# A change to a kernel

A Trainium2 kernel in raw Bass. Each change is traced through the code before it is run; then its result is given, and at the end why.

## The inputs

From the reference program:

~~~python
D_MODEL = 1024
BATCH = 1
SEQ = 512
DEPTH = 1
HG_HEADS = 8
HG_DK = 128
HG_DV = 128
HG_CHUNK = 64
RET_HEADS = 4
RET_DK = 256
RET_DV = 512
RET_CHUNK = 128
ROPE_BASE = 10000.0
PEER_HEADS = 8
PEER_NKEYS = 128
PEER_N_EXPERTS = PEER_NKEYS * PEER_NKEYS
PEER_QDIM = 256
PEER_HALF = PEER_QDIM // 2
PEER_TOPK = 16
PEER_BLOCK = 128
NORM_EPS = 1e-6
IN_SIZES = (HG_HEADS * HG_DK, HG_HEADS * HG_DK, HG_HEADS * HG_DV, HG_HEADS * HG_DV,
            RET_HEADS * RET_DK, RET_HEADS * RET_DK, RET_HEADS * RET_DV, RET_HEADS * RET_DV,
            D_MODEL, D_MODEL)
IN_WIDTH = (2 * HG_HEADS * HG_DK + 2 * HG_HEADS * HG_DV + 2 * RET_HEADS * RET_DK
            + 2 * RET_HEADS * RET_DV + 2 * D_MODEL)
CHUNK = 64
Q_BLOCK = 128
MIX = D_MODEL
W_LRU = MIX // 2
LRU_BLOCKS = 8
LRU_BW = W_LRU // LRU_BLOCKS
LRU_C = 8.0
CONV_A = 4
SB_HEADS = 4
SB_DH = MIX // 4 // SB_HEADS
SB_W = SB_HEADS * SB_DH
DF_HEADS = 4
DF_DV = MIX // 4 // DF_HEADS
DF_DQK = DF_DV // 2
CONV_FF = 3
def setup_inputs(seed=0):
    out = dict(first_inputs(seed))
    for name, value in second_inputs(seed + 1).items():
        if name != "x":
            out[name + "_2"] = value
    return out
def setup_inputs(seed=0):
    import zlib
    import numpy as np
    out = dict(_drawn_inputs(seed))
    spreads = {}
    factors = {'hg_norm_w': 3.133,
     'norm1_g_2': 3.236,
     'conv_a_b_2': 8.264,
     'b_rgate_2': 35.489,
     'b_igate_2': 33.208,
     'lam_k1_2': 8.0,
     'subln_g_2': 28.252,
     'norm2_g_2': 11.278,
     'conv_ff_b_2': 23.251,
     'final_g_2': 22.973}
    for name, (base, spread) in spreads.items():
        noise = np.random.default_rng([zlib.crc32(name.encode()), seed]).standard_normal(out[name].shape)
        drawn = base * np.exp(spread * noise) if base else spread * noise
        out[name] = __import__('jax').numpy.asarray(drawn.astype(out[name].dtype))
    for name, factor in factors.items():
        out[name] = (out[name] * factor).astype(out[name].dtype)
    return out
~~~

## The kernel

This version passes the check below. Parts that the changes do not touch are left out, as marked.

~~~python
import numpy as np
import concourse.bass as bass
from concourse import mybir
F32 = mybir.dt.float32
F32R = mybir.dt.float32r
U32 = mybir.dt.uint32
ACT = mybir.ActivationFunctionType
ALU = mybir.AluOpType
AX = mybir.AxisListType
P = 128
D = 1024
T = 512
KT = D // P
TT = T // P
DB = TT - 1
DT = DB * P
EPS = 1e-6
HG_HEADS, HG_DK = 8, 128
RET_HEADS, RET_DK, RET_DV = 4, 256, 512
PEER_HEADS, TOPK, NKEYS = 8, 16, 128
CHOICES = PEER_HEADS * TOPK
# ... lines 22 to 36 stand in the diff
CHUNKS = CHOICES // CHUNK
HELD_ROWS = 4
LRU_TILES = 4
SB_HEADS, SB_DH = 4, 64
DF_HEADS, DF_DV, DF_DQK = 4, 64, 32
FF = 2816
FF_TILES = FF // P
PLAIN_BANK = (0, 1, 5, 6, 0, 1)
UP_RING = (0, 1, 5, 6)
LAM_INIT = 0.8 - 0.6 * float(np.exp(-0.3 * 0))
LEVELS = [0, 64, 32, 16, 8, 4, 2, 1]
VEC = {}
_at = 0
for _name, _n in (("norm_mix", 8), ("bounds", 16), ("hg_norm", 8), ("norm_ffn", 8), ("final", 8),
                  ("norm1", 8), ("conv_a_w", 16), ("conv_a_b", 4), ("b_r", 4), ("b_i", 4), ("lam", 4),
                  ("subln", 1), ("norm2", 8), ("conv_ff_w", 3 * 2 * FF_TILES), ("conv_ff_b", 2 * FF_TILES),
                  ("final2", 8), ("lam_qk", 128)):
    VEC[_name] = (_at, _n)
    _at += _n
N_VEC = _at
TAB = {}
_at = 0
for _name, _n in (("identity", 128), ("later", 128), ("earlier", 128), ("halves", 128), ("iota16", 16), ("iota128", 128),
                  ("cos", 512), ("sin", 512), ("decay", RET_HEADS * 512), ("scan_keep", 512), ("distance", 512), ("levels", 8 * 128)):
# ... lines 61 to 67 left out
RAW = 4
FIRST_SUMS = 5
def sums_of_unit(u):
    n = UNITS - 1 - FIRST_SUMS
    return range(max(u - FIRST_SUMS, 0) * CHOICES // n, min(max(u + 1 - FIRST_SUMS, 0) * CHOICES // n, CHOICES))
# ... lines 73 to 78 left out
    def due(self, sem, n=1, back=0):
        self.base[sem.name] = self.base.get(sem.name, 0) + n
        value = least = self.base[sem.name] - back
        for reg, deltas, first in self.loops:
            step = deltas.get(sem.name, 0)
            if step:
                value = value + reg * step
                least += step * first
        assert least >= 0 or isinstance(value, int), sem.name
        return max(value, 0) if isinstance(value, int) else value
    def once(self, body, *args):
        before = dict(self.base)
# ... lines 91 to 105 left out
def build(nc, x, weights, vectors, tables, keys, lru_gates, out):
    top = nc.sbuf_base + (-nc.sbuf_base) % 64
    limit = nc.sbuf_usable_end
    def place(name, shape, at, dtype=F32):
        size = int(np.prod(shape[1:])) * 4
        assert top + at + size <= limit, (name, top + at + size, limit)
        return nc.alloc_sbuf_tensor_at(name, shape, dtype, offset=top + at)
    KB = 1024
# ... lines 114 to 120 left out
    SMALL = 80 * KB
# ... lines 122 to 132 left out
    A0 = TAB0 + 4 * TAB["cos"][0]
# ... lines 134 to 161 left out
    rvh = place("ret_head_v", [P, TT, RET_DV], X0)
    decay = place("decay", [P, RET_HEADS, T], X0 + 8 * KB)
    oh_hi = place("o_hg_hi", [P, 8, T], A0, F32R)
    oh_lo = place("o_hg_lo", [P, 8, T], X0, F32R)
    ga = place("gate_a", [P, 8, T], A0 + 16 * KB)
    gb = place("gate_b", [P, 8, T], A0 + 32 * KB)
    or_hi = place("o_ret_hi", [P, TT, RET_HEADS, T], A0 + 48 * KB, F32R)
    or_lo = place("o_ret_lo", [P, 16, T], W0, F32R)
    m_hi = place("merged_hi", [P, 8, T], A0 + 16 * KB, F32R)
    m_lo = place("merged_lo", [P, 8, T], A0 + 32 * KB, F32R)
    act_out_s = place("act_out_stage", [P, 2, T], A0)
    scores = place("scores", [P, TT, 16, NKEYS], A0 + 24 * KB)
    sub_keys = place("sub_keys", [P, 16, NKEYS], A0 + 56 * KB)
    peer_q = place("peer_q", [P, 16, T], A0 + 64 * KB)
    cand = place("cand", [P, PEER_HEADS, CANDS], SMALL + 2 * KB)
    place_f = place("place_f", [P, 4, CHOICES], SMALL + 6 * KB)
    low_f = place("low_f", [P, CHOICES], SMALL + 8 * KB)
    pick = place("pick", [P, CHOICES, TOPK], SMALL + 2 * KB)
    S1 = A0 + 96 * KB
    top_s = place("top_s", [P, 16, TOPK], S1)
    top_u = place("top_u", [P, 16, TOPK], S1 + KB, U32)
    best_s = place("best_s", [P, PEER_HEADS, TOPK], S1 + 3 * KB)
    best_u = place("best_u", [P, CHOICES], S1 + 3 * KB + 512, U32)
# ... lines 185 to 191 stand in the diff
    g_in = place("gates_in", [P, 2 * AHEAD, DT], A0 + 24 * KB)
    expert_w = place("expert_w", [P, KEY_SLOTS, DT], A0 + 36 * KB)
    v_raw = place("v_raw", [P, RAW, 1024], 32 * KB)
    ew_hi = place("ew_hi", [P, KEY_SLOTS, T], A0 + 64 * KB, F32R)
    ew_lo = place("ew_lo", [P, KEY_SLOTS, T], A0 + 72 * KB, F32R)
    v_hi = place("v_hi", [P, 2, 1024], A0 + 4 * KB, F32R)
    v_lo = place("v_lo", [P, 2, 1024], A0 + 12 * KB, F32R)
    summed = place("token_sums", [P, 1024], A0 + 20 * KB)
    late_slots = [place(f"v_rows{4 + n}", [P, 1024], at * KB) for n, at in enumerate((48, 52, 56, 60))]
    row_slot = [place(f"v_rows{n}", [P, 1024], A0 + at * KB) for n, at in enumerate((44, 48, 52, 56))] + late_slots
    row_w = place("row_weights", [P, CHOICES], S1 + 3 * KB)
    v_row = place("v_row_of_choice", [P, CHOICES], S1 + 2 * KB, U32)
    act_row = place("act_of_choice", [P, CHOICES], S1 + 4 * KB, U32)
    row_act = place("row_acts", [P, CHOICES], S1 + 4 * KB + 512)
    in2 = place("in2", [P, 16, T], A0)
    val2 = place("val2", [P, TT, 512], A0 + 32 * KB)
    mix_hi = place("mix_hi", [P, 8, T], A0 + 40 * KB, F32R)
    mix_lo = place("mix_lo", [P, 8, T], A0 + 56 * KB, F32R)
    B0 = A0 + 72 * KB
    lru_w = place("lru_w", [P, 8, P], B0)
    lru_y = [place(f"lru_y{n}", [P, T], B0 + (4 + 2 * n) * KB) for n in range(LRU_TILES)]
    lru_r, lru_t, lru_a, lru_root_s = ([place(f"lru_{name}{n}", [P, T], B0 + (at + 2 * n) * KB) for n in range(2)]
                                       for name, at in (("r", 12), ("t", 26), ("a", 30), ("root", 34)))
# ... lines 215 to 242 left out
    gates = nc.dram_tensor("gates", (NKEYS, NKEYS, DT), F32, kind="Internal").ap()
# ... lines 244 to 250 left out
    rows_ready, row_summed, v_hi_ready = (sem(n) for n in ("rows_ready", "row_summed", "v_hi_ready"))
# ... lines 252 to 259 left out
    gates_cleared, out_done = (sem(n) for n in ("gates_cleared", "out_done"))
    gates_added = [sem(f"gates_added{n}") for n in range(DB)]
# ... lines 262 to 281 left out
    dve_step, consts_set, h_ready, bounds_shifted, f_done = (sem(n) for n in (
        "dve_step", "consts_set", "h_ready", "bounds_shifted", "f_done"))
# ... lines 284 to 321 left out
    CONV_BANK = (7, 6, 0, 1)
# ... lines 323 to 344 left out
    def _(sp):
# ... lines 346 to 351 left out
            def four(i):
                for s in range(RAW):
                    load(i * RAW + (first + s), s)
            c.repeat(n // RAW, four)
        def opening(i):
            for s in range(RAW):
                sp.dma_start(resid[:, 2 * s:2 * s + 2, :], x[:, 2 * s:2 * s + 2, :]).then_inc(x_part[s], 16)
                load(i * RAW + s, s)
        copies = iter([(g, half, pair) for g in range(NKEYS // GROUP) for half in range(2) for pair in range(GROUP // 2)])
        def copy_values():
            g, half, pair = next(copies)
            tile = weights[START["experts"] + g * (2 * GROUP) + GROUP + half * (GROUP // 2) + pair, :, :]
            key = g * GROUP + 2 * pair
            sp.dma_start(values[key:key + 2, :, half, :].rearrange("e p n -> p e n"),
                         tile.rearrange("p (e n) -> p e n", e=2)).then_inc(values_copied, 16)
        c.once(opening, 0)
        sp.dma_start(tab[:], tables[:, 0:TAB["cos"][0]]).then_inc(tab_in, 16)
        sp.dma_start(masks[:].rearrange("p l n -> p (l n)"), tables[:, TAB["levels"][0]:TAB["levels"][0] + len(LEVELS) * P]).then_inc(masks_keys_lru_in, 16)
        sp.dma_start(scan_keep[:], tables[:, TAB["scan_keep"][0]:TAB["scan_keep"][0] + T]).then_inc(masks_keys_lru_in, 16)
        early = [*range(RAW, START["w_hg"])]
        for name, n in (("rg", 16), ("w_hg", 8), ("w_ret", 16), ("w_out", 8), ("peer_q", 16)):
            early += range(START[name], START[name] + n)
        for n, tile in enumerate(early):
# ... lines 375 to 384 stand in the diff
        def first_layer(g):
            def four(i):
                for s in range(RAW):
                    load(g * (2 * GROUP) + (i * RAW + (START["experts"] + s)), s)
            c.repeat(GROUP // RAW, four)
        c.repeat(NKEYS // GROUP, first_layer)
        def load_unit(g, i, u, first):
            sp.wait_ge(weighted, c.due(weighted, 2, back=2 * AHEAD))
            for e in range(2):
                key, slot = i * (2 * AHEAD) + (g * GROUP + 2 * u + e), 2 * u + e
                sp.dma_start(act_in[:, slot, :], acts[bass.ds(key, 1), :, 0:DT].rearrange("a p n -> (a p) n")).then_inc(key_in[u], 16)
                sp.dma_start(g_in[:, slot, :], gates[bass.ds(key, 1), :, :].rearrange("a k t -> (a k) t")).then_inc(key_in[u], 16)
            if first and u >= AHEAD // 2:
                sp.wait_ge(tile_done, VALUES)
            sp.wait_ge(split_done, c.due(split_done, 2, back=RAW if first and u < AHEAD // 2 else 2 * AHEAD))
            for half in range(2):
                tile = i * AHEAD + (START["experts"] + g * (2 * GROUP) + GROUP + half * (GROUP // 2) + u)
                sp.dma_start(raw_slot(2 * u + half), weights[bass.ds(tile, 1), :, :].rearrange("a p n -> (a p) n")).then_inc(raw_loaded[u], 16)
        for n in range(DB):
            sp.wait_ge(gates_added[n], 16 * CHOICES)
        for g in range(NKEYS // GROUP):
            for p in range(2):
                sp.wait_ge(act_spilled[p], c.due(act_spilled[p], 16 * GROUP // 2))
# ... lines 408 to 427 left out
        sp.wait_ge(final_done, 4)
        store(2, 4)
        sp.wait_ge(last_by_pool, KT // 2 + 3)
        store(7, 8)
        sp.wait_ge(final_done, 5)
        store(4, 5)
        sp.wait_ge(out_done, 16 * 5)
    @block.gpsimd
    def _(pool):
        c = Count(pool, pool_passed)
        one_col = ones[:, 0:1]
        pool.wait_ge(consts_set, 2)
        def split(slot, held=2):
            pair = slot % 2
            pool.wait_ge(raw_loaded[slot], c.due(raw_loaded[slot], 16))
            pool.wait_ge(tile_done, c.due(tile_done, 1, back=held))
            nc.gpsimd.tensor_tensor(w_hi[:, pair, :], w_raw[:, slot, :], one_col.to_broadcast((P, 1024)), ALU.mult).then_inc(hi_split, 1)
            pool.wait_ge(hi_split, c.due(hi_split))
            nc.gpsimd.tensor_tensor(w_lo[:, pair, :], w_raw[:, slot, :], f32(w_hi[:, pair, :]), ALU.subtract).then_inc(split_done, 1)
            pool.wait_ge(split_done, c.due(split_done))
        def four(i):
            for s in range(RAW):
                split(s)
# ... lines 451 to 460 stand in the diff
        pool.wait_ge(gates_cleared, 16 * CLEARS)
        for n in range(DB):
            add_gates(n)
        value_rows = values.rearrange("e p half n -> (e p) (half n)")
        act_words = acts.rearrange("e p (t one) -> (e p t) one", one=1)
        def fetch_rows(j):
            if j >= ROW_SLOTS:
                pool.wait_ge(row_summed, j - j % 2 - ROW_SLOTS + 2)
            pool.indirect_dma_start(
                out=row_slot[j % ROW_SLOTS][:], out_offset=None, in_=value_rows,
# ... lines 471 to 482 stand in the diff
        for p in range(2):
            pool.wait_ge(act_spilled[p], 16 * NKEYS // 2)
        fetch_acts(0)
        for j in range(HELD_ROWS, CHUNK):
            fetch_rows(j)
        for n in range(1, CHUNKS):
            fetch_acts(n)
            for j in range(n * CHUNK, n * CHUNK + CHUNK):
                fetch_rows(j)
        for s in range(RAW):
            c.due(raw_loaded[s], 16 * 2 * NKEYS // RAW)
        c.due(tile_done, 2 * NKEYS)
        tile = START["experts"] + 2 * NKEYS
        pool.wait_ge(split_done, c.due(split_done, 2 * NKEYS))
        c.repeat((START["out_2"] - tile) // RAW, four)
        def held_split(p):
            slot = 2 + p
            hi, lo = w_held[p]
            pool.wait_ge(raw_loaded[slot], c.due(raw_loaded[slot], 16))
            c.due(tile_done)
            if p == 0:
                pool.wait_ge(sb_z_done, TT * SB_HEADS)
                pool.wait_ge(df_p_ready, TT * 3 + 2)
# ... lines 506 to 525 left out
        for j in range(0, KT, 2):
            pool.wait_ge(last_by_act, j + 2)
            nc.gpsimd.tensor_tensor(last_sq[:, j, :], last_sq[:, j, :], last_sq[:, j + 1, :], ALU.add).then_inc(last_by_pool, 1)
# ... lines 529 to 533 left out
    def _(pe):
# ... lines 535 to 642 left out
        pe.wait_ge(consts_set, 2)
# ... lines 644 to 650 left out
        def tile_part(p, acc, part):
            if part == 0:
                pe.wait_ge(acc_read_act, c.due(acc_read_act, 1, back=2))
                pe.wait_ge(split_done, c.due(split_done))
            for k in (2 * part, 2 * part + 1):
                col = slice(k * P, (k + 1) * P)
                ins = three(acc, w_hi[:, p, col], w_lo[:, p, col], h_hi[:, k, :], h_lo[:, k, :], k == 0, k == KT - 1)
            if part == 3:
# ... lines 659 to 767 left out
                    if k == KT - 1:
                        pe.wait_ge(merged, c.due(merged, 0))
                    col = slice(k * P, (k + 1) * P)
                    ins = three(bank[0][:], w_hi[:, 0, col], w_lo[:, 0, col], m_hi[:, k, :], m_lo[:, k, :], k == 0, k == KT - 1)
                ins.then_inc(tile_done, 1)
        pe.wait_ge(acc_read_dve, c.due(acc_read_dve, 0, back=1))
        fresh_fm(16, 4, 0, acc_read_act)
        settle()
        pe.wait_ge(masks_keys_lru_in, 48)
        for tt in range(TT):
            pe.wait_ge(score_read, c.due(score_read, 4, back=8))
            for n in range(16):
                ins = mm(score_bank(tt, n // 4)[:, n % 4 * P:n % 4 * P + P], peer_q[:, n, tt * P:tt * P + P], sub_keys[:, n, :],
                         start=n % 4 == 0, stop=n % 4 == 3)
            ins.then_inc(score_done, 1)
        pe.wait_ge(score_read, c.due(score_read, 0, back=4))
        def first_layer(i):
            for n in range(RAW):
                hi, lo = value_slot(n)
                pe.wait_ge(acc_read_act, c.due(acc_read_act, 1, back=2))
                pe.wait_ge(split_done, c.due(split_done))
                for k in range(KT):
                    col = slice(k * P, (k + 1) * P)
                    ins = three(bank[n % 2][:], hi[:, col], lo[:, col], h_hi[:, k, :], h_lo[:, k, :], k == 0, k == KT - 1)
# ... lines 792 to 798 stand in the diff
        def second_layer(first, last):
            for q in range(2):
                for half in range(2):
                    pe.wait_ge(split_done, c.due(split_done))
                    hi, lo = value_slot(q * 2 + half)
                    ends = last and q == 1
                    for e in range(2):
                        if half == 0:
                            pe.wait_ge(ew_ready, c.due(ew_ready))
                        for m in range(4):
                            if first and q == half == e == 0 and m == 1:
                                pe.wait_ge(acc_read_act, c.due(acc_read_act, 0))
                            col = slice(e * 512 + m * P, e * 512 + m * P + P)
                            ins = three(bank[half * 4 + m][:, 0:DT], hi[:, col], lo[:, col],
                                        ew_hi[:, q * 2 + e, 0:DT], ew_lo[:, q * 2 + e, 0:DT],
                                        first and q == 0 and e == 0, ends and e == 1)
                            if ends and half == e == 1:
                                ins = turn_sums(4 + m)
                                if m < 3:
                                    ins.then_inc(bank_summed, 1)
                    if ends and half == 0:
                        pe.wait_ge(row_summed, CHOICES)
                        for m in range(4):
# ... lines 822 to 919 left out
        def late_part(n, parts):
            acc = bank[4 if n == 1 else 5]
            for part in parts:
                if part == 0:
# ... lines 924 to 928 left out
                for k in (2 * part, 2 * part + 1):
# ... lines 930 to 932 left out
                if part == 3:
                    ins.then_inc(tile_done, 1)
        def filler(h, first, end):
            for part in range(first, end):
                late_part(3 + 3 * h + part // 4, (part % 4,))
# ... lines 938 to 1086 left out
        pe.wait_ge(acc_read_dve, c.due(acc_read_dve, 0, back=1))
# ... lines 1088 to 1101 left out
        pe.wait_ge(ff_ready, c.due(ff_ready, 0, back=1))
        pe.wait_ge(acc_read_act, c.due(acc_read_act, 0))
        pe.wait_ge(acc_read_dve, c.due(acc_read_dve, 0, back=2))
# ... lines 1105 to 1126 left out
    def _(act):
# ... lines 1128 to 1171 left out
        act.wait_ge(consts_set, 1)
# ... lines 1173 to 1197 left out
        def far_decays(i, e):
# ... lines 1199 to 1203 left out
            for n, (j, bias) in enumerate(((1, None), (2, total[1]), (3, skip[:]), (2, None), (3, total[2]), (3, None))):
                extra = {} if bias is None else {"bias": bias}
# ... lines 1206 to 1243 left out
        for tt in range(TT):
# ... lines 1245 to 1343 left out
        for tt in range(TT):
# ... lines 1345 to 1358 left out
        for key in range(NKEYS - 2):
# ... lines 1360 to 1362 left out
            if key % CHOICE_TILES == SHARES_AT and key // CHOICE_TILES < TT:
# ... lines 1364 to 1369 left out
        def key_hi(key):
            act.wait_ge(weighted, key + 1)
            fn(ew_hi[:, key % KEY_SLOTS, 0:DT], expert_w[:, key % KEY_SLOTS, :], ACT.Copy).then_inc(ew_hi_ready, 1)
# ... lines 1373 to 1415 left out
        act.wait_ge(plain_read, c.due(plain_read, 6, back=2))
# ... lines 1417 to 1591 left out
    def _(dve):
        c = Count(dve, dve_passed)
        ve = nc.vector
# ... lines 1595 to 1597 left out
        def pair(hi, lo, value, done):
            ve.tensor_copy(hi, value).then_inc(dve_step, 1)
            dve.wait_ge(dve_step, c.due(dve_step))
            tt_(lo, value, f32(hi), ALU.subtract).then_inc(done, 1)
            dve.wait_ge(done, c.due(done))
        def square_added(k, slot=0, at=2):
            dve.wait_ge(sq_staged, c.due(sq_staged))
            if k:
                tt_(sq[:, slot, :], sq[:, slot, :], bank[at + k % 2][:], ALU.add).then_inc(sq_added, 1)
# ... lines 1607 to 1618 left out
                tt_(where(u), bank[PLAIN_BANK[u]][:], rstd[:], ALU.mult).then_inc(plain_read, 1)
            def scale(k):
                stt(bank[2 + k % 3][:], resid[:, k, :], gain(k), bank[7][:], ALU.mult, ALU.mult).then_inc(norm_scaled, 1)
            for u in range(plain - 2):
                evict(u)
            if between:
                between()
            dve.wait_ge(rstd_spread, c.due(rstd_spread))
            for k in range(3):
                scale(k)
            evict(plain - 2)
            dve.wait_ge(h_ready, c.due(h_ready, KT))
            for k in range(KT):
                dve.wait_ge(norm_hi, c.due(norm_hi))
                tt_(h_lo[:, k, :], bank[2 + k % 3][:], f32(h_hi[:, k, :]), ALU.subtract).then_inc(h_ready, 1)
                dve.wait_ge(h_ready, c.due(h_ready))
                if k + 3 < KT:
                    scale(k + 3)
                if k == 3:
                    evict(plain - 1)
            dve.wait_ge(norm_scaled, c.due(norm_scaled, KT))
            dve.wait_ge(plain_read, c.due(plain_read, plain))
        ve.memset(eps[:], EPS).then_inc(consts_set, 1)
# ... lines 1642 to 1647 stand in the diff
        dve.wait_ge(dve_step, c.due(dve_step))
        tt_(tiny[:, 0:8], b0, tiny[:, 16:24], ALU.subtract).then_inc(dve_step, 1)
        dve.wait_ge(dve_step, c.due(dve_step))
        tt_(tiny[:, 8:16], b1, tiny[:, 16:24], ALU.subtract).then_inc(bounds_shifted, 1)
        dve.wait_ge(bounds_shifted, c.due(bounds_shifted))
        for k in range(KT):
            plain_low(k, v("norm_mix", k))
            square_added(k)
        tt_(gains[:, 8:16], v("final", 0, 8), v("final", 0, 8), ALU.mult).then_inc(dve_step, 1)
        dve.wait_ge(dve_step, c.due(dve_step))
        ts(gains[:, 8:16], gains[:, 8:16], EPS, None, ALU.add).then_inc(gains_ready, 1)
        ve.memset(gains[:, 16:17], EPS * EPS).then_inc(gains_ready, 1)
        tt_(gains[:, 0:8], v("final", 0, 8), v("norm1", 0, 8), ALU.mult).then_inc(dve_step, 1)
        dve.wait_ge(dve_step, c.due(dve_step))
        normed_parts(lambda k: v("norm_mix", k), 4, lambda u: hk[:, u, :])
        dve.wait_ge(tab_in, c.due(tab_in, 16))
        dve.wait_ge(bounds_exp, c.due(bounds_exp))
        tt_(tiny[:, 16:24], tiny[:, 0:8], tiny[:, 8:16], ALU.add).then_inc(dve_step, 1)
        dve.wait_ge(dve_step, c.due(dve_step))
        ve.reciprocal(tiny[:, 16:24], tiny[:, 16:24]).then_inc(dve_step, 1)
        dve.wait_ge(dve_step, c.due(dve_step))
        tt_(tiny[:, 24:32], tiny[:, 0:8], tiny[:, 16:24], ALU.mult).then_inc(dve_step, 1)
        dve.wait_ge(dve_step, c.due(dve_step))
        ts(tiny[:, 32:40], tiny[:, 24:32], -1.0, 1.0, ALU.mult, ALU.add).then_inc(dve_step, 1)
        dve.wait_ge(dve_step, c.due(dve_step))
        dve.wait_ge(acc_read_act, c.due(acc_read_act, 8))
        for h in range(HG_HEADS):
            ts(hb[:, h, :], hk[:, h, :], tiny[:, 32 + h:33 + h], tiny[:, 24 + h:25 + h], ALU.mult, ALU.add).then_inc(dve_step, 1)
            dve.wait_ge(dve_step, c.due(dve_step))
        ts(hk[:], hb[:], -1.0, 1.0, ALU.mult, ALU.add).then_inc(f_done, 1)
# ... lines 1678 to 1680 left out
        def scan(h):
            ve.tensor_tensor_scan(one(hb, h), scan_keep[:], one(hb, h), 0.0, ALU.mult, ALU.add).then_inc(decay_done, 1)
# ... lines 1683 to 1721 left out
        def far_start(i, e):
            tiles = one(hb, i).rearrange("p (j n) -> p j n", n=P)
            tt_(e, tiles[:, 0:3, P - 1:P].to_broadcast((P, 3, P)), tiles[:, 0:3, :], ALU.subtract).then_inc(far_e_ready, 1)
            tt_(skip[:], tiles[:, 1, P - 1:P], tiles[:, 2, P - 1:P], ALU.add).then_inc(far_e_ready, 1)
# ... lines 1726 to 1763 left out
        def turned_by_position(i):
            dve.wait_ge(ret_s_done, c.due(ret_s_done, 0))
            cos, sin = cos_sin[:, 0, :], cos_sin[:, 1, :]
            for n, (src, dst) in enumerate(((rq, rot_q), (rk, rot_k))):
                x1, x2 = one(src, i * 2), one(src, i * 2 + 1)
                for m, (f1, f2, op) in enumerate(((cos, sin, ALU.subtract), (sin, cos, ALU.add))):
# ... lines 1770 to 1772 left out
                    done = rot_ready if n == m == 1 else dve_step
                    tt_(dst[:, m, :], rtmp[:, 0, :], rtmp[:, 1, :], op).then_inc(done, 1)
                    dve.wait_ge(done, c.due(done))
        def ret_head(i, last=False):
# ... lines 1777 to 1788 left out
            for m in range(4):
                o = rv[:, m, bass.ds(i * RET_DV, T)]
                done = normed if m == 3 else dve_step
                tt_(o, o, bank[6][:], ALU.mult).then_inc(done, 1)
# ... lines 1793 to 1800 left out
                gain = vec[:, bass.ds(n + VEC["hg_norm"][0], 1)]
                stt(one(hq_, n), one(hq_, n), gain, tmp[:, p, :], ALU.mult, ALU.mult).then_inc(normed, 1)
                dve.wait_ge(normed, c.due(normed))
        c.once(hg_norm, 0)
        dve.wait_ge(cos_distance_in, 32)
        turned_by_position(0)
        c.loop(1, HG_HEADS // 2, hg_norm)
        c.once(ret_head, 0)
        c.loop(1, RET_HEADS - 1, ret_head)
        c.once(ret_head, RET_HEADS - 1, True)
        def gate(p, o, hi, lo):
            dve.wait_ge(silu_done, c.due(silu_done))
            c.alone()
            tt_(bank[p][:], o, bank[p][:], ALU.mult).then_inc(gate_product, 1)
            dve.wait_ge(gate_hi, c.due(gate_hi))
            c.alone()
            tt_(lo, bank[p][:], f32(hi), ALU.subtract).then_inc(gated, 1)
            dve.wait_ge(gated, c.due(gated))
        def hg_gate(i):
            for p in range(2):
                n = i * 2 + p
                gate(p, one(hq_, n), one(oh_hi, n), one(oh_lo, n))
        def ret_gate(h):
# ... lines 1824 to 1829 stand in the diff
            for p in range(2):
                dve.wait_ge(tile_done, c.due(tile_done))
                g = one(ga, i * 2 + p)
                tt_(g, g, bank[p][:], ALU.mult).then_inc(acc_read_dve, 1)
                dve.wait_ge(acc_read_dve, c.due(acc_read_dve))
        c.repeat(4, branch_hg)
        c.base[tile_done.name] = START["w_ret"]
        def merge(i):
            for p in range(2):
                n = i * 2 + p
                dve.wait_ge(tile_done, c.due(tile_done, 2))
                tt_(bank[p][:], one(gb, n), bank[p][:], ALU.mult).then_inc(dve_step, 1)
                dve.wait_ge(dve_step, c.due(dve_step))
                tt_(bank[p][:], one(ga, n), bank[p][:], ALU.add).then_inc(merge_summed, 1)
                dve.wait_ge(merge_hi, c.due(merge_hi))
                c.alone()
# ... lines 1846 to 1852 stand in the diff
            dve.wait_ge(acc_read_dve, c.due(acc_read_dve))
        for k in range(KT):
            if k % 2 == 0:
                dve.wait_ge(x_part[k // 2], 32)
            to_residual(k, bank[k % 2])
            plain_low(k, v("norm_ffn", k))
            square_added(k)
        normed_parts(lambda k: v("norm_ffn", k), 4, lambda u: peer_q[:, u, :])
        lam, u, z, z2, s = v("lam", 0, 4), tiny[:, 0:4], tiny[:, 4:8], tiny[:, 8:12], tiny[:, 12:16]
        ts(z, lam, -1.0, None, ALU.mult).then_inc(dve_step, 1)
        dve.wait_ge(dve_step, c.due(dve_step))
        tt_(z, z, lam, ALU.min).then_inc(lam_by_dve, 1)
        dve.wait_ge(lam_by_dve, c.due(lam_by_dve))
        dve.wait_ge(lam_by_act, c.due(lam_by_act))
        ts(z2, u, 2.0, None, ALU.add).then_inc(dve_step, 1)
        dve.wait_ge(dve_step, c.due(dve_step))
        ve.reciprocal(z2, z2).then_inc(dve_step, 1)
        dve.wait_ge(dve_step, c.due(dve_step))
        tt_(z, u, z2, ALU.mult).then_inc(dve_step, 1)
        dve.wait_ge(dve_step, c.due(dve_step))
        tt_(z2, z, z, ALU.mult).then_inc(dve_step, 1)
        dve.wait_ge(dve_step, c.due(dve_step))
        ts(s, z2, 1.0 / 17, 1.0 / 15, ALU.mult, ALU.add).then_inc(dve_step, 1)
        dve.wait_ge(dve_step, c.due(dve_step))
        for odd in (13, 11, 9, 7, 5, 3, 1):
            tt_(s, s, z2, ALU.mult).then_inc(dve_step, 1)
            dve.wait_ge(dve_step, c.due(dve_step))
            ts(s, s, 1.0 / odd, None, ALU.add).then_inc(dve_step, 1)
# ... lines 1881 to 1885 left out
        stt(s, s, 2.0, u, ALU.mult, ALU.add).then_inc(dve_step, 1)
# ... lines 1887 to 1892 left out
        ve.tensor_reduce(tiny[:, 56:58], tmp[:, 0, 0:64].rearrange("p (a n) -> p a n", n=32), AX.X, ALU.add).then_inc(dve_step, 1)
# ... lines 1894 to 1913 left out
        def keys_by_half(tt):
            return bank[6 + tt % 2][:, 0:16 * TOPK].rearrange("p (h two r) -> p two h r", two=2, r=TOPK)
        def places_of(tt):
            return bank[6 + tt % 2][:, 16 * TOPK:16 * TOPK + 2 * CHOICES].rearrange("p (a n) -> p a n", n=CHOICES)
        def choose_halves(tt, first, end):
# ... lines 1919 to 1925 left out
            ve.tensor_copy(bank[6 + tt % 2][:, 0:16 * TOPK].rearrange("p (n r) -> p n r", r=TOPK), top_u[:]).then_inc(dve_step, 1)
            by_half = top_s[:].rearrange("p (h two) r -> p two h r", two=2)
            n = FULL_ROWS * TOPK
            for first, rows, width, part in ((0, FULL_ROWS, TOPK, cand[:, :, 0:n]), (FULL_ROWS, TOPK - FULL_ROWS, SHORT, cand[:, :, n:CANDS])):
                shape = (P, PEER_HEADS, rows, width)
                tt_(part.rearrange("p h (a b) -> p h a b", b=width), by_half[:, 0, :, first:first + rows].unsqueeze(3).to_broadcast(shape),
                    by_half[:, 1, :, 0:width].unsqueeze(2).to_broadcast(shape), ALU.add).then_inc(dve_step, 1)
            dve.wait_ge(dve_step, c.due(dve_step, 3))
        def choose(first=0, end=PEER_HEADS):
            best16([(cand[:, h, :], best_s[:, h, :], best_u[:, h * TOPK:h * TOPK + TOPK]) for h in range(first, end)])
# ... lines 1936 to 1938 left out
            for n, (op, amount) in enumerate(((ALU.logical_shift_right, 4), (ALU.bitwise_and, TOPK - 1),
# ... lines 1940 to 1942 left out
            tt_(best_s[:], best_s[:], denom[:, 0, :].unsqueeze(2).to_broadcast((P, PEER_HEADS, TOPK)), ALU.subtract).then_inc(best_shifted, 1)
        def places(tt):
# ... lines 1945 to 1948 left out
            ts(place_f[:, 2, :], place_f[:, 2, :], -(FULL_ROWS * TOPK // SHORT - FULL_ROWS), None, ALU.add).then_inc(dve_step, 1)
# ... lines 1950 to 1952 left out
            tt_(place_f[:, 2:4, :], place_f[:, 2:4, :], low_f[:].unsqueeze(1).to_broadcast((P, 2, CHOICES)), ALU.mult).then_inc(dve_step, 1)
            dve.wait_ge(dve_step, c.due(dve_step))
            tt_(places_of(tt), place_f[:, 0:2, :], place_f[:, 2:4, :], ALU.add).then_inc(dve_step, 1)
            dve.wait_ge(dve_step, c.due(dve_step))
        def pick_keys(tt, n):
            p3 = pick[:]
            p4 = pick[:].rearrange("p (h k) r -> p h k r", k=TOPK)
            tt_(p3, places_of(tt)[:, n, :].unsqueeze(2).to_broadcast((P, CHOICES, TOPK)),
                t_("iota16").unsqueeze(1).to_broadcast((P, CHOICES, TOPK)), ALU.is_equal).then_inc(dve_step, 1)
            dve.wait_ge(dve_step, c.due(dve_step))
            tt_(p4, p4, keys_by_half(tt)[:, n].unsqueeze(2).to_broadcast((P, PEER_HEADS, TOPK, TOPK)), ALU.mult).then_inc(dve_step, 1)
            dve.wait_ge(dve_step, c.due(dve_step))
        def picked(n):
            ve.tensor_reduce(chosen[:, n, :], pick[:], AX.X, ALU.add).then_inc(dve_step, 1)
            dve.wait_ge(dve_step, c.due(dve_step))
        def chosen_gates(tt):
            dve.wait_ge(best_exp, c.due(best_exp))
            ve.tensor_reduce(denom[:, 0, :], best_s[:], AX.X, ALU.add).then_inc(dve_step, 1)
# ... lines 1971 to 1973 left out
            tt_(chosen[:, 3, :].rearrange("p (h k) -> p h k", k=TOPK), best_s[:],
                denom[:, 1, :].unsqueeze(2).to_broadcast((P, PEER_HEADS, TOPK)), ALU.mult).then_inc(dve_step, 1)
            dve.wait_ge(dve_step, c.due(dve_step))
        def count_tokens():
            tt_(pick[:, :, 0], t_("identity"), t_("iota128"), ALU.mult).then_inc(dve_step, 1)
            dve.wait_ge(dve_step, c.due(dve_step))
            ve.tensor_reduce(tiny[:, 62:63], pick[:, :, 0], AX.X, ALU.add).then_inc(dve_step, 1)
            dve.wait_ge(dve_step, c.due(dve_step))
        def place_rows(tt):
            ts(tiny[:, 44:45], tiny[:, 62:63], float(tt * P), None, ALU.add).then_inc(dve_step, 1)
            stt(low_f[:], chosen[:, 0, :], float(NKEYS), chosen[:, 1, :], ALU.mult, ALU.add).then_inc(dve_step, 1)
            dve.wait_ge(dve_step, c.due(dve_step, 2))
            if tt == DB:
                ve.tensor_copy(v_row[:], low_f[:]).then_inc(dve_step, 1)
            else:
                ve.tensor_copy(chosen[:, 2, :], low_f[:]).then_inc(dve_step, 1)
            dve.wait_ge(dve_step, c.due(dve_step))
            ts(low_f[:], low_f[:], float(DT if tt < DB else T), tiny[:, 44:45], ALU.mult, ALU.add).then_inc(dve_step, 1)
            dve.wait_ge(dve_step, c.due(dve_step))
            if tt == DB:
                ve.tensor_copy(act_row[:], low_f[:]).then_inc(rows_ready, 1)
            else:
                ve.tensor_copy(gate_at[:, tt, :], low_f[:]).then_inc(dve_step, 1)
                dve.wait_ge(dve_step, c.due(dve_step))
# ... lines 1998 to 2014 stand in the diff
            tt_(lo, w_raw[:, n % RAW, :], f32(hi), ALU.subtract).then_inc(split_done, 1)
        def choices(tt, part):
            if part in (0, 1, 3, 4):
                choose_halves(tt, *{0: (0, 5), 1: (5, 9), 3: (9, 14), 4: (14, 16)}[part])
            elif part == 5:
                choose(0, PEER_HEADS // 2)
            elif part == 6:
                choose(PEER_HEADS // 2)
            elif part == 8:
                places(tt)
            elif part == 9:
                pick_keys(tt, 0)
            elif part == 10:
                picked(0)
                pick_keys(tt, 1)
            elif part == 12:
                picked(1)
                chosen_gates(tt)
            elif part == 13:
                place_rows(tt)
            elif part > 13 and tt < DB:
                merge_equal(tt, part - 14)
        count_tokens()
        dve.wait_ge(split_done, START["experts"])
        for n in range(2):
            tile_lo(n)
        for n in range(2, NKEYS):
            tile_lo(n)
            if n - 2 < TT * CHOICE_TILES:
                choices((n - 2) // CHOICE_TILES, (n - 2) % CHOICE_TILES)
        def weigh_key(key):
            s, u = key % (2 * AHEAD), key // 2
            if key >= KEY_SLOTS:
                dve.wait_ge(ew_ready, key - KEY_SLOTS + 1)
            dve.wait_ge(key_in[u % AHEAD], 64 * (u // AHEAD + 1))
            tt_(expert_w[:, key % KEY_SLOTS, :], act_in[:, s, :], g_in[:, s, :], ALU.mult).then_inc(weighted, 1)
        def key_lo(key):
            s = key % KEY_SLOTS
            dve.wait_ge(weighted, key + 1)
            dve.wait_ge(ew_hi_ready, key + 1)
            tt_(ew_lo[:, s, 0:DT], expert_w[:, s, :], f32(ew_hi[:, s, 0:DT]), ALU.subtract).then_inc(ew_ready, 1)
        def value_lo(n):
            hi, lo = value_slot(n)
            dve.wait_ge(v_hi_ready, NKEYS + n + 1)
            tt_(lo, raw_slot(n), f32(hi), ALU.subtract).then_inc(split_done, 1)
        def add_row(j):
            chunk, rows = j // CHUNK, row_slot[j % ROW_SLOTS]
            if j % CHUNK == 0:
# ... lines 2063 to 2069 stand in the diff
            else:
                dve.wait_ge(row_summed, j)
                stt(summed[:], rows[:], row_w[:, j:j + 1], summed[:], ALU.mult, ALU.add).then_inc(row_summed, 1)
        def unit(u):
            sums = sums_of_unit(u)
            value_lo(2 * u)
            if len(sums) > 0:
                add_row(sums[0])
            key_lo(2 * u)
            key_lo(2 * u + 1)
            value_lo(2 * u + 1)
            if len(sums) > 2:
                add_row(sums[1])
            for key in range(2 * u + 2, min(2 * u + 4, NKEYS)):
                weigh_key(key)
            if len(sums) > 1:
                add_row(sums[-1])
        for key in range(2):
            weigh_key(key)
        for key in range(2):
            key_lo(key)
        for key in range(2, 4):
            weigh_key(key)
        value_lo(0)
# ... lines 2094 to 2096 left out
        def sweep_added(k):
            tt_(bank[k][:], resid[:, k, :], bank[k][:], ALU.add).then_inc(x_added, 1)
# ... lines 2099 to 2119 left out
        def lru_conv(n):
            xa, y, part = in2[:, n, :], lru_y[n], bank[CONV_BANK[n]]
            dve.wait_ge(conv_begun, c.due(conv_begun))
            for back in (3, 2):
                stt(part[:, back:T], xa[:, 0:T - back], v("conv_a_w", (3 - back) * 4 + n), part[:, back:T], ALU.mult, ALU.add).then_inc(dve_step, 1)
                dve.wait_ge(dve_step, c.due(dve_step))
            stt(y[:, 1:T], xa[:, 0:T - 1], v("conv_a_w", 8 + n), part[:, 1:T], ALU.mult, ALU.add).then_inc(conv_done, 1)
            ve.tensor_copy(y[:, 0:1], part[:, 0:1]).then_inc(conv_done, 1)
# ... lines 2128 to 2133 left out
        def lru_states(pair):
# ... lines 2135 to 2139 left out
            for n in both:
                var = recurrence_bank(n)[0]
                dve.wait_ge(lru_decays, 6 * pair + 5 + n % 2)
                stt(var[:], var[:], 1.0, lru_t[n % 2][:], ALU.add, ALU.mult).then_inc(lru_var, 1)
            dve.wait_ge(dve_step, c.due(dve_step, 2))
            for n in both:
# ... lines 2146 to 2149 left out
                ve.tensor_tensor_scan(lru_h[:, n, :], lru_a[n % 2][:], u[:], 0.0, ALU.mult, ALU.add).then_inc(lru_scanned, 1)
# ... lines 2151 to 2164 left out
        ts(tiny[:, 60:61], tiny[:, 60:61], LAM_INIT, -1.0, ALU.add, ALU.mult).then_inc(dve_step, 1)
# ... lines 2166 to 2172 left out
        def sb_softplus(h):
# ... lines 2174 to 2177 left out
            for j in range(TT):
                N = T - j * P
                dve.wait_ge(sb_ln, TT * h + j + 1)
                stt(sbw[h][:, j, 0:N], z[:, j, 0:N], 0.0, sbt[:, j, 0:N], ALU.max, ALU.add).then_inc(dve_step, 1)
# ... lines 2182 to 2188 left out
        def earlier_only(h, done):
            tt_(sbw[h][:, :, 0:P], sbw[h][:, :, 0:P], t_("earlier").unsqueeze(1).to_broadcast((P, TT, P)), ALU.mult).then_inc(done, 1)
# ... lines 2191 to 2205 left out
        def df_logits(h, i):
# ... lines 2207 to 2214 left out
            ve.tensor_reduce(df_stat[:, 0:2], dfs[:, :, 0:N], AX.X, ALU.min).then_inc(df_max, 1)
        def df_maps(h, i):
# ... lines 2217 to 2226 left out
            stt(dfp[:, 0:N], e[:, 1, 0:N], stat[10], dfp[:, 0:N], ALU.mult, ALU.add).then_inc(df_p_ready, 1)
# ... lines 2228 to 2308 left out
        def ff_pair(i, first):
            for p in range(2):
# ... lines 2311 to 2314 left out
                stt(y[:, 1:T], bank[UP_RING[first + p]][:, 0:T - 1], w[1], y[:, 1:T], ALU.mult, ALU.add).then_inc(dve_step, 1)
                dve.wait_ge(dve_step, c.due(dve_step))
                stt(y[:, 2:T], bank[UP_RING[first + p]][:, 0:T - 2], w[0], y[:, 2:T], ALU.mult, ALU.add).then_inc(acc_read_dve, 1)
# ... lines 2318 to 2332 left out
        dve.wait_ge(tile_done, c.due(tile_done, FF_TILES, back=1))
        for n in range(KT):
# ... lines 2335 to 2338 left out
            tt_(resid[:, n, :], resid[:, n, :], bank[n][:], ALU.add).then_inc(down_read, 1)
# ... lines 2340 to 2346 left out
def tables_of_shapes():
    f = np.float32
    tab = np.zeros((P, N_TAB), f)
# ... lines 2350 to 2369 left out
    masks = np.zeros((P, len(LEVELS), P), f)
# ... lines 2371 to 2377 left out
def kernel(**inputs):
# ... lines 2379 to 2400 left out
    up = fm(a["w_ff_up_2"][0]).reshape(2, FF_TILES, P, 1024).transpose(1, 0, 2, 3).reshape(-1, P, 1024)
# ... lines 2402 to 2418 left out
        np.broadcast_to(lam_qk, (P, 128))], axis=1)
    gates_2 = np.zeros((P, 8, P), np.float32)
# ... lines 2421 to 2440 left out
~~~

## The check

Each version is built for the chip and then run in the instruction-level simulator with its race detector on. The run must end, and the outputs must be finite and agree with the reference within bounds. A version can fail by a data race, a semaphore race, a deadlock, NaN or inf, wrong values, a read of memory that it has not written, or a refusal by the build. The simulator fills memory that was never written with NaN and refuses most reads of bytes that still belong to an earlier tile.

## Change 1, to the kernel above

~~~diff
--- before.py
+++ after.py
@@ -22,15 +22,17 @@
 FULL_ROWS, SHORT = 4, 4
 CANDS = FULL_ROWS * TOPK + (TOPK - FULL_ROWS) * SHORT
 GROUP = 32
-CHOICE_TILES = 22
-MERGE_PARTS = 8
+CHOICE_TILES = 30
+MERGE_PARTS = 16
 SHARES_AT = 7
-HEAD_CHOICES = TOPK
+PART = CHOICES // MERGE_PARTS
 KEY_SLOTS = 4
 UNITS = NKEYS // 2
 AHEAD = 4
 COPY_FROM = 8
-CLEARS = 8
+CLEARS = 64
+CLEAR_FROM = 10
+IN_FLIGHT = 24
 PAIR_SLOTS = 4
 ROW_SLOTS = 2 * PAIR_SLOTS
 CHUNK = 8
@@ -185,7 +187,7 @@
     place_u = place("place_u", [P, 4, CHOICES], S1, U32)
     chosen = place("chosen", [P, 4, CHOICES], S1 + 5 * KB)
     denom = place("denom", [P, 2, PEER_HEADS], S1 + 7 * KB)
-    zeros = place("zeros", [P, DT], S1 + 12 * KB)
+    zeros = place("zeros", [P, DT], A0 + 110 * KB)
     gate_at = place("gate_row_of_choice", [P, DB, CHOICES], S1 + 8 * KB, U32)
     gate_of = place("gate_of_choice", [P, DB, CHOICES], S1 + 10 * KB)
     act_in = place("acts_in", [P, 2 * AHEAD, DT], A0 + 80 * KB)
@@ -375,10 +377,10 @@
             load(tile, n % RAW)
             if COPY_FROM <= n < COPY_FROM + NKEYS:
                 copy_values()
-            clear = n - (len(early) - CLEARS)
+            clear = n - CLEAR_FROM
             if clear == 0:
                 sp.wait_ge(consts_set, 3)
-            if clear >= 0:
+            if 0 <= clear < CLEARS:
                 some = NKEYS // CLEARS
                 sp.dma_start(gates[clear * some:clear * some + some, :, :].rearrange("e k t -> k e t"),
                              zeros[:].unsqueeze(1).to_broadcast((P, some, DT))).then_inc(gates_cleared, 16)
@@ -451,10 +453,11 @@
         c.repeat(START["experts"] // RAW, four)
         gate_words = gates.rearrange("e k (t one) -> (e k t) one", one=1)
         def add_gates(n):
-            pool.wait_ge(rows_ready, n + 1)
             for j in range(CHOICES):
-                if j and j % HEAD_CHOICES == 0:
-                    pool.wait_ge(gates_added[n], 16 * j)
+                if j % PART == 0:
+                    pool.wait_ge(rows_ready, n * MERGE_PARTS + j // PART + 1)
+                    if j >= IN_FLIGHT:
+                        pool.wait_ge(gates_added[n], 16 * (j - IN_FLIGHT + PART))
                 pool.indirect_dma_start(
                     out=gate_words, out_offset=bass.IndirectOffsetOnAxis(ap=gate_at[:, n, j:j + 1], axis=0),
                     in_=gate_of[:, n, j:j + 1], in_offset=None).then_inc(gates_added[n], 16)
@@ -471,12 +474,12 @@
                 in_offset=bass.IndirectOffsetOnAxis(ap=v_row[:, j:j + 1], axis=0)).then_inc(v_row_in[j // 2 % PAIR_SLOTS], 16)
         def fetch_acts(n):
             if n > 1:
-                pool.wait_ge(rows_ready, TT + (n - 1))
+                pool.wait_ge(rows_ready, DB * MERGE_PARTS + 1 + (n - 1))
             for j in range(n * CHUNK, n * CHUNK + CHUNK):
                 pool.indirect_dma_start(
                     out=row_act[:, j:j + 1], out_offset=None, in_=act_words,
                     in_offset=bass.IndirectOffsetOnAxis(ap=act_row[:, j:j + 1], axis=0)).then_inc(row_act_in[n % 2], 16)
-        pool.wait_ge(rows_ready, TT)
+        pool.wait_ge(rows_ready, DB * MERGE_PARTS + 1)
         pool.wait_ge(values_copied, 16 * NKEYS)
         for j in range(HELD_ROWS):
             fetch_rows(j)
@@ -792,7 +795,7 @@
                 ins.then_inc(tile_done, 1)
         c.repeat(NKEYS // RAW, first_layer)
         pe.wait_ge(score_read, c.due(score_read, 0))
-        pe.wait_ge(rows_ready, TT)
+        pe.wait_ge(rows_ready, DB * MERGE_PARTS + 1)
         pe.wait_ge(acc_read_act, c.due(acc_read_act, 0, back=1))
         def turn_sums(k):
             return nc.tensor.transpose(bank[k][:, DT:T], summed[:, k * P:k * P + P], t_("identity"))
@@ -1642,6 +1645,7 @@
         dve.wait_ge(consts_set, 1)
         ve.memset(ones[:], 1.0).then_inc(consts_set, 1)
         dve.wait_ge(consts_set, 2)
+        ve.memset(zeros[:], 0.0).then_inc(consts_set, 1)
         dve.wait_ge(consts_in, c.due(consts_in, 16))
         b0, b1 = v("bounds", 0, 8), v("bounds", 8, 8)
         tt_(tiny[:, 16:24], b0, b1, ALU.max).then_inc(dve_step, 1)
@@ -1824,6 +1828,7 @@
             for m in range(4):
                 gate(m % 2, rv[:, m, bass.ds(h * RET_DV, T)], or_hi[:, m, bass.ds(h, 1), :].rearrange("p a n -> p (a n)"), one(or_lo, h * 4 + m))
         c.repeat(4, hg_gate)
+        dve.wait_ge(gates_cleared, 16 * CLEARS)
         c.repeat(RET_HEADS, ret_gate)
         c.base[tile_done.name] = START["w_hg"] + 16
         def branch_hg(i):
@@ -1846,7 +1851,6 @@
                 tt_(one(m_lo, n), bank[p][:], f32(one(m_hi, n)), ALU.subtract).then_inc(merged, 1)
                 dve.wait_ge(merged, c.due(merged))
         c.repeat(4, merge)
-        ve.memset(zeros[:], 0.0).then_inc(consts_set, 1)
         def to_residual(k, acc):
             dve.wait_ge(tile_done, c.due(tile_done))
             tt_(resid[:, k, :], resid[:, k, :], acc[:], ALU.add).then_inc(acc_read_dve, 1)
@@ -1998,17 +2002,13 @@
         def merge_equal(tt, part):
             n = CHOICES // MERGE_PARTS
             big, own = (P, n, CHOICES), slice(part * n, part * n + n)
-            pairs = pick[:].rearrange("p a b -> p (a b)").rearrange("p (j k) -> p j k", k=CHOICES)
+            pairs = pick[:, 0:n * CHOICES // TOPK, :].rearrange("p a b -> p (a b)").rearrange("p (j k) -> p j k", k=CHOICES)
             tt_(pairs, chosen[:, 2, own].unsqueeze(2).to_broadcast(big), chosen[:, 2, :].unsqueeze(1).to_broadcast(big), ALU.is_equal).then_inc(dve_step, 1)
             dve.wait_ge(dve_step, c.due(dve_step))
             tt_(pairs, pairs, chosen[:, 3, :].unsqueeze(1).to_broadcast(big), ALU.mult).then_inc(dve_step, 1)
             dve.wait_ge(dve_step, c.due(dve_step))
-            done = rows_ready if part == MERGE_PARTS - 1 else dve_step
-            ve.tensor_reduce(gate_of[:, tt, own], pairs, AX.X, ALU.add).then_inc(done, 1)
-            if done is rows_ready:
-                dve.wait_ge(rows_ready, tt + 1)
-            else:
-                dve.wait_ge(done, c.due(done))
+            ve.tensor_reduce(gate_of[:, tt, own], pairs, AX.X, ALU.add).then_inc(rows_ready, 1)
+            dve.wait_ge(rows_ready, tt * MERGE_PARTS + part + 1)
         def tile_lo(n):
             hi, lo = value_slot(n)
             dve.wait_ge(v_hi_ready, n + 1)
@@ -2063,7 +2063,7 @@
                 col = slice(j, j + CHUNK)
                 dve.wait_ge(row_act_in[chunk % 2], 16 * CHUNK * (chunk // 2 + 1))
                 tt_(row_w[:, col], row_act[:, col], chosen[:, 3, col], ALU.mult).then_inc(rows_ready, 1)
-                dve.wait_ge(rows_ready, TT + (chunk + 1))
+                dve.wait_ge(rows_ready, DB * MERGE_PARTS + 1 + (chunk + 1))
             dve.wait_ge(v_row_in[j // 2 % PAIR_SLOTS], 32 * (j // ROW_SLOTS + 1))
             if j == 0:
                 ts(summed[:], rows[:], row_w[:, 0:1], None, ALU.mult).then_inc(row_summed, 1)
~~~

### Trace

1. The hunks, in order.
 - Constants: `CHOICE_TILES` 22 to 30, `MERGE_PARTS` 8 to 16, `PART` = 128/16 = 8, `CLEARS` 8 to 64, new `CLEAR_FROM` 10 and `IN_FLIGHT` 24. `HEAD_CHOICES` (16) is gone.
 - `zeros` moves from S1+12 KB (A0+108 KB) to A0+110 KB, 1536 bytes.
 - SP: 64 clears of two keys each at n = 10..73, on `gates_cleared`.
 - Pool `add_gates`: per-part `rows_ready` waits and a sliding wait on `gates_added[n]`.
 - Pool `fetch_acts`, the PE wait and `add_row`: the `rows_ready` base goes from TT to 49.
 - DVE: the `zeros` memset moves to the start; a `gates_cleared` wait is added before `ret_gate`; the old memset is removed.
 - `merge_equal`: 8 choices a part, each part incrementing `rows_ready`.

2. Does the clear slicing cover `gates`? `some = NKEYS // CLEARS` = 2. Clear 0 writes keys 0:2, clear 31 writes 62:64, clear 63 writes 126:128. The source `zeros[:].unsqueeze(1).to_broadcast((P, some, DT))` is [128, 2, 384], matching "k e t". Pool waits `16 * CLEARS` = 1024, the total of 64 increments of 16, so no partial count is used. Closed.

3. Is n = 73 reached? `copy_values` must run for n = 8..135 to give the 128 copies awaited by `values_copied, 16 * NKEYS`, so `early` has at least 136 entries. All 64 clears are issued.

4. Who writes `zeros` before the first clear? DVE waits `consts_set` 2, then `ve.memset(zeros[:], 0.0).then_inc(consts_set, 1)` gives 3, and SP waits 3 at clear 0. Increments 1, 2 and 3 come from one engine with waits between the earlier ones, so waits of 1 and 2 elsewhere keep their meaning. Closed.

5. Who else uses A0+110..111.5 KB? Printed neighbours: `or_hi` ends at A0+80, `peer_q` at A0+96, `gate_of` at A0+107.5, and `lru_root_s` ends at B0+38 = A0+110. `or_lo` is 32 KB at W0, and W0 is left out; were it A0+80, its last 2 KB tile would begin at A0+110. `ret_gate` is the writer of `or_lo`, and `dve.wait_ge(gates_cleared, 16 * CLEARS)` stands in front of it. The early buffers of lines 134 to 161 are left out, so an earlier owner of those bytes cannot be checked.

6. Can that DVE wait hang? The last clear follows the load at n = 73. The w_hg count `START["w_hg"] + 16` puts the 16 rg tiles ahead of w_hg, after `range(RAW, START["w_hg"])`. That range has at least 136 - 64 = 72 entries, so n = 73 is at worst the second rg tile, with its load issued on slots that free by earlier splits. Four raw slots mean that load needs the split of the tile four back, which precedes rg. That split needs only tiles already consumed by PE before the first `ret_gate`. No cycle appears.

7. The schedule of `choices`. TT * 30 = 120 and n-2 runs 0..125, so parts 0..29 run for all four tt. Parts 14..29 give `merge_equal` parts 0..15. ACT's share test fires at keys 7, 37, 67, 97, all under 126, at the same offset from DVE's part 6 as before. Closed.

8. The `rows_ready` count. Tile 0 gives 1..16, tile 1 17..32, tile 2 33..48, and `place_rows(3)` gives 49 = `DB * MERGE_PARTS + 1`. DVE's wait `tt * MERGE_PARTS + part + 1` matches: (0,0) 1, (1,7) 24, (2,15) 48. Chunk 0 in `add_row` makes 50, and `fetch_acts(2)` waits 49 + 1 = 50. PE's 49 comes after the last read of banks 6 and 7 by `pick_keys`. Closed.

9. `merge_equal` shapes. `pick[:, 0:8*128//16, :]` is 64 x 16 = 1024 elements, viewed as 8 x 128, equal to `big` = (128, 8, 128). The reduce writes `gate_of[:, tt, own]`, 8 columns. Each consecutive DVE step has a wait. Closed.

10. Does Pool read a part before it exists? At j = 0, n = 0 it waits 1; at j = 64 it waits 9; at j = 120 it waits 16. Part j/8 makes exactly that count, and `gate_at` is written in `place_rows` before part 14. Closed.

11. The flow control on `gates_added[n]`. For j = 0..23 no completion wait is made, so 24 scatters are issued. At j = 24 the wait is 16 * (24-24+8) = 128, with 24 * 16 = 384 outstanding at most. At j = 32 it is 256 with 32 issued; at j = 120, 16 * 104 = 1664 with 120 issued. Previously the wait was `16 * j` with exactly j issued, a full drain. Question: does 128 identify the first eight scatters? The Trainium skill's DMA page says that the SDMA engines finish independently, that completion is not FIFO, and that a count shared by DMAs in flight can be filled by the later ones. Any mixture of the 24 scatters' increments can therefore meet it. Elsewhere the printed code spreads in-flight DMAs over `raw_loaded[slot]`, `v_row_in[j // 2 % PAIR_SLOTS]` and `row_act_in[n % 2]`, whose waits are for full counts. This wait is unlike them and stays open.

12. Does the loss of the drain order matter for data? Choices 0..15 are one head, with distinct experts per token. With 24 in flight, head 0 and head 1 overlap. If a token chose the same expert in both, both scatters write the same `gates` word with nothing between them. `merge_equal` makes both values the same sum, so the result is unharmed, but the writes are unordered. Whether such a pair falls in one window depends on the data. The skill says that nothing orders DMAs across the 16 engines. This also stays open.

13. The last SP wait, `gates_added[n], 16 * CHOICES` = 2048, is the full total, so later reads of `gates` are ordered.

14. Weighing: counts, shapes and the move of `zeros` close on the printed lines, apart from the unseen early layout. The partial wait on `gates_added[n]` arises at j = 24 of the first tile on every schedule, and it is met by different sets of increments. The duplicate writes need a coincidence in the data and come second. The forecast is a semaphore race at that wait. The doubt is that a checker might take the Pool queue's completions as ordered, since the wait only limits the queue.

Verdict before the run: it fails with a semaphore race (chance of passing: 42 in 100).

### Result

The version failed with a data race.

~~~text
RaceCondition: Single-core race (core 0)
WRITE(gates) without proper synchronization with prior op WRITE(gates) that updates gates_added0 to 176, but this WRITE only waited on gates_added0 >= 0. Both are SDMA packets (numbered per (queue, engine) ring, over the whole run, in the order their producers registered them): prior is packet #10 on SWDGE queue 0 (qPoolDynamic) engine 9; current is packet #20 on SWDGE queue 0 (qPoolDynamic) engine 9: same ring (engine 9), but no packet from #10 up to (not including) #20 carries DMB or WB, and a bit on the later packet itself orders nothing before it. Remedy: DMB or WB on the earlier packet (o [cut]
Prior Instruction I-1933 :  PL DMACopy out=[dt.float32@gates_set:[[1, 6291456], [1, 1]]] in=[dt.float32@gate_of_choice_114_set+10:[[384, 128], [1, 1]], dt.uint32@gate_row_of_choice_113_set+10:[[384, 128], [1, 1]], R[Pool_last_index_1931]] queue=qPoolDynamic mode=Copy oob_is_err=True cce_op=AluOpType.bypass single_packet=False ant_dge_precooked=False  update:S[gates_added0]+=16
Current Instruction I-1964 :  PL DMACopy out=[dt.float32@gates_set:[[1, 6291456], [1, 1]]] in=[dt.float32@gate_of_choice_114_set+20:[[384, 128], [1, 1]], dt.uint32@gate_row_of_choice_113_set+20:[[384, 128], [1, 1]], R[Pool_last_index_1962]] queue=qPoolDynamic mode=Copy oob_is_err=True cce_op=AluOpType.bypass single_packet=False ant_dge_precooked=False  update:S[gates_added0]+=16
~~~

## Trying a fix

Step 12 found it: `gates_added0` 176 is 16 * 11, so the prior packet is choice 10 (head 0), and the current `+20` is choice 20 (head 1), waiting >= 0. A repair must drain at head boundaries; this also removes step 11's partial count.

~~~diff
--- before.py
+++ after.py
@@ -33,5 +33,5 @@
 CLEARS = 64
 CLEAR_FROM = 10
-IN_FLIGHT = 24
+IN_FLIGHT = TOPK
 PAIR_SLOTS = 4
 ROW_SLOTS = 2 * PAIR_SLOTS
@@ -457,6 +457,6 @@
                 if j % PART == 0:
                     pool.wait_ge(rows_ready, n * MERGE_PARTS + j // PART + 1)
-                    if j >= IN_FLIGHT:
-                        pool.wait_ge(gates_added[n], 16 * (j - IN_FLIGHT + PART))
+                    if j and j % IN_FLIGHT == 0:
+                        pool.wait_ge(gates_added[n], 16 * j)
                 pool.indirect_dma_start(
                     out=gate_words, out_offset=bass.IndirectOffsetOnAxis(ap=gate_at[:, n, j:j + 1], axis=0),
~~~

At j = 16, 32 and so on, exactly j scatters are issued and all 16 * j increments are awaited, so two heads of one tile never overlap. Within a head each token's experts differ, and tiles have different tokens. The part waits on `rows_ready`, the 64 early clears and the moved `zeros` stay. No new count arises and no cycle appears. The remaining risk is a second fault later in the run, for instance at the 49-based `rows_ready` waits, which recount correctly. Chance of passing: 86 in 100.

The patched version passed the check.

The run confirms that a full drain between heads ends the reported race and that no second fault follows in the simulator; it was not run on a chip. The patch cures the fault: two heads' scatters of one tile are now ordered. It gives up the sliding window of 24, and so the overlap across heads. The per-part `rows_ready` waits, the 64 clears and the moved `zeros` stay, and the run that passed tests them together, with a full drain between heads as before the change. That a token's experts within one head differ rests partly on `best16`, whose lines are left out, and the earlier owners of the bytes of `zeros` are left out too; for both, the passed check is the only evidence here.

## Why change 1 failed

The Trainium skill's DMA page gives the rule: a shared ring orders no two writes; the ordering that a kernel author has is a wait for the first one's full completion. Before the change `pool.wait_ge(gates_added[n], 16 * j)` stood between every two heads of one tile.

`merge_equal` sums the same row for both scatters, so by the code a chip should store the right word either way. Not run on a chip.

The trace in hindsight. Step 12 had the real pair: two heads overlapping on one word. It then left this open because it "depends on the data", and step 14 ranked it below the wait of step 11, which "arises at j = 24".

The order in the code says otherwise. Head 1 starts at j = 16, so j = 16 to 23 are issued beside head 0 before that wait is reached. With 128 tokens in each of three tiles and eight heads, a shared expert was a case to reckon with; `merge_equal` exists for it. The same value in both writes does not order them, and step 12 let that soften the finding.

Step 11 read the partial wait correctly as naming no particular eight scatters. The later scatters' increments are ordered after neither the wait nor the increments that it counts, so it is unsafe as well, but no run shows a semaphore race there. The patched version lacks it: each wait equals the full total issued. The counts in steps 2, 8 and 11 hold.

To carry over. When a change lets more DMAs that write one tensor be in flight, check within which group their destinations are distinct, and whether the new window lets writes of two groups be in flight together without a wait for the full completion of the first; equal values do not count as order for the race detector.
